# A change to a kernel

A Trainium2 kernel in raw Bass. Each change is traced through the code before it is run; then its result is given, and at the end why.

## The inputs

From the reference program:

~~~python
D_MODEL = 1024
BATCH = 1
SEQ = 256
DEPTH = 2
GRID_W = 64
CTX_LEN = 256
N_MIXERS = 2
N_MOD = 9
D_FF = 2816
GMLP_D_FF = 6 * D_MODEL
GMLP_HALF = GMLP_D_FF // 2
CHUNK = 128
GMLP_GROUPS = 8
HEAD_DIM = 128
N_HEADS = D_MODEL // HEAD_DIM
N_KV_HEADS = 2
Q_DIM = N_HEADS * HEAD_DIM
KV_DIM = N_KV_HEADS * HEAD_DIM
ROPE_THETA = 10000.0
Q_BLOCK = 128
LN_EPS = 1e-5
RMS_EPS = 1e-6
ALPHA = (2.0 * DEPTH) ** 0.25
BETA = (8.0 * DEPTH) ** -0.25
N_A = (DEPTH + 1) // 2
N_B = DEPTH // 2
EPS = 1e-6
NEG_INF = -1e30
HEAD_DIM_2 = 64
ATT_HEADS = 8
ATT_WIDTH = ATT_HEADS * HEAD_DIM_2
MOBA_BLOCK = 256
MOBA_TOPK = 3
MOBA_Q_CHUNK = 32
CONV_WIDTH = 256
CONV_GROUPS = 4
CONV_KERNEL = 31
GLA_HEADS = 4
GLA_DK = 64
GLA_DV = 64
GLA_KWIDTH = GLA_HEADS * GLA_DK
GLA_VWIDTH = GLA_HEADS * GLA_DV
GLA_GATE_RANK = 16
GLA_TAU = 16.0
GLA_CHUNK = 64
MIX_WIDTH = ATT_WIDTH + CONV_WIDTH + GLA_VWIDTH
FFN_RES = 0.5
_drawn_inputs = setup_inputs
def setup_inputs(seed=0):
    out = dict(first_inputs(seed))
    for name, value in second_inputs(seed + 1).items():
        if name != "x":
            out[name + "_2"] = value
    return out
def setup_inputs(seed=0):
    import zlib
    import numpy as np
    out = dict(_drawn_inputs(seed))
    spreads = {}
    factors = {'ctx': 4.063,
     'b_mod': 3.234,
     'gmlp_ln_g': 8.0,
     'gmlp_ln_b': 8.0,
     'gmlp_b_s': 8.0,
     'attn_q_norm': 8.0,
     'attn_k_norm': 8.0,
     'ffn1_norm_2': 5.497,
     'mix_norm_2': 3.299,
     'q_norm_2': 8.0,
     'k_norm_2': 8.0,
     'conv_b_2': 8.0,
     'conv_norm_g_2': 19.009,
     'conv_norm_b_2': 49.742,
     'gla_gate_b_2': 7.935,
     'gla_out_norm_2': 7.383,
     'ffn2_norm_2': 5.323}
    for name, (base, spread) in spreads.items():
        noise = np.random.default_rng([zlib.crc32(name.encode()), seed]).standard_normal(out[name].shape)
        drawn = base * np.exp(spread * noise) if base else spread * noise
        out[name] = __import__('jax').numpy.asarray(drawn.astype(out[name].dtype))
    for name, factor in factors.items():
        out[name] = (out[name] * factor).astype(out[name].dtype)
    return out
~~~

## The kernel

This version passes the check below. Parts that the changes do not touch are left out, as marked.

~~~python
from contextlib import ExitStack
import numpy as np
import concourse.bass as bass
from concourse import mybir
P = 128
B2 = 6
F32 = mybir.dt.float32
F32R = mybir.dt.float32r
I32 = mybir.dt.int32
ALU = mybir.AluOpType
ACT = mybir.ActivationFunctionType
AX = mybir.AxisListType
D = 1024
# ... lines 14 to 23 left out
GM_FIRST = 4
SG_GROUPS = 8
HEADS, KV_HEADS, HD = 8, 2, 128
QKV = (HEADS + 2 * KV_HEADS) * HD
M_HEADS, M_HD = 8, 64
G_HEADS, G_D = 4, 64
IN_W = 3088
CONV_K = 31
ALPHA = (2.0 * DEPTH) ** 0.25
LN_EPS, RMS_EPS = 1e-5, 1e-6
NEG = -1e30
FIRST = 2
ROUND = 1.5 * 2.0 ** 23
TURN = (6.28125, 0.0019350051879882812, 3.019915981956753e-07)
PI_BELOW = 3.1415925
CW = 256
LAST_TAKEN, LAST_LOADED = (0, 1, 3, 5), (0, 2, 4, 5)
# ... lines 41 to 47 stand in the diff
TWO_LOADS = {True: (5, 6, 7, 7, 8, 9, 9, 10, 11, 11, 12, 12), False: (3, 4, 5, 6, 7, 8, 9, 9, 10, 11, 11, 12)}
TWO_COLUMNS = {True: (7, 10), False: (6, 10)}
NEXT_MODS, NEXT_LOADS, NEXT_COLUMNS = (2, 2, 3, 3, 4, 4, 5, 5), (3, 3, 5, 5, 6, 6, 7, 7), (5, 7)
FF_COLUMNS = (10, 18)
NATURAL, MIXED = tuple(range(8)), (0, 1, 4, 5, 6, 7, 2, 3)
MIX_TAPS = (0, 0, 0, 6, 12, 18, 24, 31, 31, 31, 31, 31)
MIX_POOL_TAPS, MIX_DVE_TAPS = (7, 10, 24), (24, 28, 31)
def plan():
    subs = []
    for l in range(DEPTH):
        both = (0, 1)
        last = l == DEPTH - 1
        mixer = "attn" if l % 2 else "gmlp"
        subs.append(dict(block=1, layer=l, kind="ffn", part=0, streams=both, post=both))
        subs.append(dict(block=1, layer=l, kind=mixer, part=1, streams=both, post=(0,) if last else both))
        subs.append(dict(block=1, layer=l, kind="ffn", part=2, streams=(0,) if last else both,
                         post=(0,) if last else both))
    for l in range(DEPTH):
        for part, kind in enumerate(("ffn", "mix", "ffn")):
            subs.append(dict(block=2, layer=l, kind=kind, part=part, streams=(0,), post=(0,)))
    n = dict(unit=FIRST, inq=FIRST, h=FIRST, sg=0, group=0, half=0, pre=0, tr=0, mix=0, tile=0, hi=0, sqa=0, sqp=0)
    for i, s in enumerate(subs):
        s["i"] = i
        s.update({"n_" + k: v for k, v in n.items()})
        ns = len(s["streams"])
        n["pre"] += ns
        if s["block"] == 2:
            s["m"] = i - B2
            s["order"] = MIXED if s["kind"] == "mix" else NATURAL
# ... lines 77 to 115 left out
class Stages:
    def __init__(self, sem, names):
        self.sem, self.names, self.at = sem, names.split(), 0
    def done(self, name, ins):
        self.skip(name)
        ins.then_inc(self.sem, 1)
    def skip(self, name):
        assert self.names[self.at] == name, (name, self.names[self.at])
        self.at = (self.at + 1) % len(self.names)
    def wait(self, eng, name, turn):
        eng.wait_ge(self.sem, turn * len(self.names) + self.names.index(name) + 1)
class Steps:
    def __init__(self, eng, sem, start=0):
        self.eng, self.sem, self.n, self.loop = eng, sem, start, None
# ... lines 130 to 136 left out
    def wait(self, n):
        self.eng.wait_ge(self.sem, self.value(n))
# ... lines 139 to 147 left out
def program(nc, ins, out, subs):
    u_end = subs[-1]["n_unit"] + dict(ffn=33, gmlp=36, attn=10, mix=16)[subs[-1]["kind"]]
    with ExitStack() as ctx:
        def sb(name, shape, dt=F32):
            return ctx.enter_context(nc.sbuf_tensor(name, shape, dt))
        def sem(name):
            return ctx.enter_context(nc.semaphore(name))
# ... lines 155 to 198 left out
        xh2, xl2, qt_t, kt_t, qeo, sc_t, states = alias(
            ("xh2", [P, KD, XS], F32R), ("xl2", [P, KD, XS], F32R), ("qt_t", [P, 2, T], F32), ("kt_t", [P, 2, T], F32),
            ("qeo", [P, 2, 2, T], F32), ("sc_t", [P, 8, P], F32), ("states", [P, 2, 3, P], F32))
        _, pt0, pt1 = alias(("before_pt0", [P, 2 * KD * XS], F32), ("pt0", [P, 2, 4, T], F32), ("pt1", [P, 2, 4, P], F32))
        p_b, p_c = ht[:].rearrange("p a (h q) -> p (a h) q", h=2), sg[:].rearrange("p a (h q) -> p (a h) q", h=4)
# ... lines 204 to 237 left out
        _, p_a = alias(("before_p_a", [P, TT * (3072 + D + 256)], F32), ("p_a", [P, 4, T], F32))
# ... lines 239 to 274 left out
        x_ready, xt_ready = sem("x_ready"), sem("xt_ready")
        hi_ready, lo_ready = sem("hi_ready"), sem("lo_ready")
# ... lines 277 to 286 left out
        col_full = sem("col_full")
        gain_full, gain_used = sem("gain_full"), sem("gain_used")
        in_full, x_full, ident_ready, svec_ready = sem("in_full"), sem("x_full"), sem("ident_ready"), sem("svec_ready")
        vstep, pstep, astep = sem("vstep"), sem("pstep"), sem("astep")
        out_full = sem("out_full")
        ws_full, wst_ps, wst_ready = sem("ws_full"), sem("wst_ps"), sem("wst_ready")
        gm_full, vg_ready, sgu_ps = sem("gm_full"), sem("vg_ready"), sem("sgu_ps")
        gm_ht, by_free = sem("gm_ht"), sem("by_free")
        att_full = sem("att_full")
        AA = Stages(sem("attention_act"), "sq_k sq_0 kt sq_1 sq_2 qt_0 sq_3 qt_1 exp_0 qt_2 exp_1 ptc_0 exp_2 hi_0 ptc_1 exp_3 hi_1 "
                                          "ptc_2 exp_4 hi_2 qt_3 ptc_3 exp_5 hi_3 ptc_4 exp_6 hi_4 ptc_5 exp_7 hi_5 ptc_6 hi_6 "
                                          "ptc_7 hi_7")
        AV = Stages(sem("attention_dve"), "sum_k k_turned sum_0 q_0 sum_1 sum_2 q_1 q_2 max_0 sum_3 norm_0 max_1 norm_1 "
                                          "max_2 q_3 lo_0 norm_2 max_3 lo_1 norm_3 max_4 lo_2 norm_4 max_5 lo_3 norm_5 max_6 lo_4 "
                                          "norm_6 max_7 lo_5 norm_7 lo_6 lo_7")
        AP_ = Stages(sem("attention_pe"), "k_t q_0 s_0 q_1 q_2 s_1 pt_0 s_2 pv_0 pt_1 s_3 pv_1 pt_2 s_4 pv_2 q_3 pt_3 s_5 pv_3 "
# ... lines 303 to 312 stand in the diff
        def mod_of(s):
            w, b = ("w_mod", "b_mod") if s["block"] == 1 else ("ada_w_2", "ada_b_2")
            return ins[w][s["layer"]].rearrange("(p j) n -> p j n", j=KD), ins[b], 3 * D * s["part"]
        def conds(s):
            return (0, 1)[:len(s["streams"])]
        def ffn_w(s):
            l = s["layer"]
            if s["block"] == 1:
                return ins["ffn_w_in"][l, s["part"] // 2], ins["ffn_w_out"][l, s["part"] // 2]
            n = "ffn1" if s["part"] == 0 else "ffn2"
            return ins[n + "_w_in_2"][l], ins[n + "_w_out_2"][l]
        def mods_taken(per, j, i):
            if per == 8:
                at = LAST_TAKEN if isinstance(i, int) and i == 2 else (0, 2, 4, 6)
                return [(i, q) for q in range(4) if at[q] == j]
            return [(i, q) for q in ((0, 1), (2,), (3,), ())[j]] if per == 4 else [(j // 2, 2 * (j % 2) + q) for q in (0, 1)]
        def mods_loaded(per, j, i):
# ... lines 330 to 367 left out
        def order_in(s):
            return NATURAL if s["i"] == B2 else subs[s["i"] - 1]["order"]
# ... lines 370 to 391 left out
        def _(sp):
# ... lines 393 to 462 left out
            for s in subs:
# ... lines 464 to 524 left out
                elif s["kind"] == "mix":
                    w_in = ins["mix_w_in_2"][s["layer"]].rearrange("(k p) n -> p k n", p=P)
                    w_out = ins["mix_w_out_2"][s["layer"]].rearrange("(m p) n -> p m n", p=P)
                    for idx in range(16):
# ... lines 529 to 532 left out
                        else:
                            m = 2 * MIX_OUT[idx - 12]
# ... lines 535 to 544 left out
        def _(pool):
# ... lines 546 to 606 left out
            for s in subs:
# ... lines 608 to 665 left out
                elif s["kind"] == "mix":
# ... lines 667 to 670 left out
                    MA.wait(pool, "ch_t", s["n_mix"])
# ... lines 672 to 686 left out
                    MV.wait(pool, "taps", s["n_mix"])
# ... lines 688 to 695 left out
        def _(act):
            steps = Steps(act, astep)
            def split_next(u, i=0, each=0):
                slot = (u + 1) % 2
                act.wait_ge(wraw_full[slot], i * (16 * each) + 32 * ((u + 1) // 2 + 1))
                act.wait_ge(w_used, i * each + u)
                act.activation(wh[:, slot], wraw[:, slot], ACT.Copy).then_inc(whi_done, 1)
# ... lines 703 to 751 left out
            for s in subs:
# ... lines 753 to 827 left out
                    def unit(i, split=True):
                        if i and split:
                            split_next(u0 + i)
                        if i < 6:
                            act.wait_ge(w_used, u0 + i + 1)
                            at = ATT_UNITS[i] * CW
                            if i < 2:
                                for k, to in enumerate((ql[:, :, at:at + CW], kvc[:, :, i * CW:(i + 1) * CW])):
                                    op = act.activation(to, ps[:, 2 * i + k].rearrange("p (t c) -> p t c", t=TT), ACT.Copy)
                            else:
                                op = act.activation(ql[:, :, at:at + CW], ps[:, i % 2].rearrange("p (t c) -> p t c", t=TT), ACT.Copy)
                            op.then_inc(pair_free, 1)
                            act.wait_ge(pair_free, q0 + i + 2)
# ... lines 841 to 896 left out
                elif s["kind"] == "mix":
                    u0, q0, turn = s["n_unit"], s["n_inq"], s["n_mix"]
                    def stage(name, ins_):
                        MA.done(name, ins_)
                        MA.wait(act, name, turn)
                    def unit(i, split=True):
                        if i == 0:
                            act.wait_ge(mix_full, 160 * (turn + 1) + 32)
                            MA.done("cgh", act.activation(cgh, cg_raw, ACT.Copy))
                        if split:
                            split_next(u0 + i)
                        if i < 12:
                            act.wait_ge(w_used, u0 + i + 1)
                            at = MIX_UNITS[i] * CW
                            src = ps[:, i % 2].rearrange("p (t c) -> p t c", t=TT)
                            if i == 1:
                                stage("sig", act.activation(hx[:], src, ACT.Sigmoid))
                                act.sem_inc(pair_free, 1)
                            elif i == 11:
                                stage("silu", act.activation(gg[:], src, ACT.Silu))
                                act.sem_inc(pair_free, 1)
                            else:
                                act.activation(proj[:, :, at:at + CW], src, ACT.Copy).then_inc(pair_free, 1)
                        if i in (2, 5, 6):
                            split_next(u0 + i + 1)
                        if i < 10:
                            taps(MIX_TAPS[i], MIX_TAPS[i + 1])
                    def taps(start, end):
                        for n in range(start, end):
                            if n == 0:
                                MP.wait(act, "h_t", turn)
# ... lines 928 to 937 left out
                    def exps(name, b, to, first):
                        MV.wait(act, "max_" + name, turn)
                        heads, keys = to.shape[1], to.shape[2]
                        for i in range(heads):
                            op = act.activation(to[:, i], ps[:, b + i // (heads // 2), i % (heads // 2) * keys:(i % (heads // 2) + 1) * keys],
                                                ACT.Exp, bias=negm[:, first + i:first + i + 1],
                                                accum_out=den[:, 0, first + i:first + i + 1])
                        MA.done("exp_" + name, op)
                    def high(name, chunk, banks):
                        n = 2 * len(banks)
                        MA.done("hi_" + name, act.activation(
                            xh2[:, chunk:chunk + n, 0:T],
                            ps[:, banks[0]:banks[0] + len(banks)].rearrange("p a (c q) -> p (a c) q", q=T), ACT.Copy))
# ... lines 951 to 957 left out
                    MV.wait(act, "absz", turn)
# ... lines 959 to 963 left out
                    MP.wait(act, "sums", turn)
                    sums = [ps[:, b].rearrange("p (t c) -> p t c", t=TT) for b in (4, 5)]
                    act.activation(e1[:], sums[0], ACT.Exp, scale=1.0 / 16.0)
                    act.activation(e2[:], sums[0], ACT.Exp, scale=-1.0 / 16.0)
                    act.activation(e3[:], sums[1], ACT.Exp, scale=1.0 / 16.0)
                    stage("decays", act.activation(decay, ps[:, 6, 64:72], ACT.Exp, scale=1.0 / 16.0))
                    unit(5)
                    MV.wait(act, "sum_q", turn)
# ... lines 972 to 975 left out
                    MP.wait(act, "heads", turn)
                    stage("q2", act.activation(q2.rearrange("p a b -> p (a b)"), ps[:, 2:4].rearrange("p a b -> p (a b)"), ACT.Copy))
                    unit(8, False)
                    MP.wait(act, "qk_t", turn)
# ... lines 980 to 984 left out
                    MP.wait(act, "o", turn)
                    stage("o_copy", act.activation(om[:, :, 768:1024], ps[:, 6].rearrange("p (t c) -> p t c", t=TT), ACT.Copy))
                    stage("o_sq", act.activation(hx[:], om[:, :, 768:1024], ACT.Square))
                    exps("c", 2, p_c, 0)
                    split_next(u0 + 11)
                    exps("b", 4, p_b, 8)
                    act.activation(table_scrap[:, 0:1], ones[:, 0:1], ACT.Silu)
                    unit(11, False)
                    act.activation(table_scrap[:, 1:2], ones[:, 0:1], ACT.Exp)
                    MP.wait(act, "omt", turn)
                    high("gla", 6, (6,))
                    exps("a", 0, p_a[:], 12)
                    act.activation(table_scrap[:, 2:3], ones[:, 0:1], ACT.Silu)
                    MP.wait(act, "pt_c", turn)
                    MA.done("pt_c", act.activation(pt0[:, :, :, 0:P], ps[:, 2:4].rearrange("p r (h q) -> p r h q", h=4), ACT.Copy))
                    unit(12)
# ... lines 1001 to 1013 stand in the diff
                    arrive(nxt)
            for n in range(8):
                act.wait_ge(fin_tr, n + 1)
                act.activation(x[:, 1, :, n * P:(n + 1) * P], ps[:, n, 0:T].rearrange("p (t f) -> p t f", t=TT), ACT.Copy)\
                    .then_inc(out_ready, 1)
        @block.vector
        def _(dve):
            steps = Steps(dve, vstep)
            steps.link(dve.memset(st[:], 0.0))
            dve.sem_inc(wlo_done, FIRST + 1)
            dve.sem_inc(pair_free, FIRST + 1)
            dve.sem_inc(h_ready, FIRST + 1)
            dve.sem_inc(w_used, FIRST)
            dve.sem_inc(mod_used, 2 + 8)
            steps.link(dve.memset(biasrow[:], 0.0))
            dve.sem_inc(bias_used, 1 + 2)
# ... lines 1030 to 1061 left out
            def split_next(u, i=0, each=0):
                slot = (u + 1) % 2
                dve.wait_ge(whi_done, i * each + (u + 2))
                dve.tensor_tensor(wl[:, slot], wraw[:, slot], wh[:, slot].bitcast(F32), ALU.subtract)\
                    .then_inc(wlo_done, 1)
# ... lines 1067 to 1105 left out
            def split_input(r, c):
                for half in range(2):
                    dve.wait_ge(pre_hi, 2 * r + 1 + half)
                    at = slice(4 * half, 4 * half + 4)
# ... lines 1110 to 1240 left out
            def arrive(s, nxt):
# ... lines 1242 to 1262 left out
                for n in range(9):
                    if n < 8:
                        j = NATURAL[n]
# ... lines 1266 to 1282 left out
            def ask_factors(sums, d):
                steps.link(dve.tensor_scalar(sums, sums, 1.0 / d, RMS_EPS, ALU.mult, ALU.add))
# ... lines 1285 to 1324 left out
            for s in subs:
# ... lines 1326 to 1445 left out
                elif s["kind"] == "gmlp":
                    u0, q0 = s["n_unit"], s["n_inq"]
                    def stats(idx, j, i):
# ... lines 1449 to 1453 left out
                    for i in range(GM_UNITS):
# ... lines 1455 to 1460 left out
                        stats(i, i % 2, 0)
# ... lines 1462 to 1525 left out
                elif s["kind"] == "attn":
# ... lines 1527 to 1530 left out
                    def unit(i):
                        split_next(u0 + i)
                    def sums(name, squares, to):
# ... lines 1534 to 1536 left out
                    def turn(a, factor, g, done):
                        heads = a.rearrange("p t (h d) -> p t h d", d=HD)
                        steps.link(dve.tensor_tensor(heads, heads, factor.rearrange("p (t h) -> p t h", t=TT).unsqueeze(3)
                                                     .broadcast_to([P, TT, 2, HD]), ALU.mult))
                        lo, hi = heads[:, :, :, 0:64], heads[:, :, :, 64:128]
# ... lines 1542 to 1554 left out
                    def query_sums(u):
                        sums("%d" % u, tm1[:, 2 + u % 2].rearrange("p (n d) -> p n d", d=HD), nrm1[:, 4 * u:4 * u + 4])
# ... lines 1557 to 1564 left out
                    def normalise(h):
                        AA.wait(dve, "exp_%d" % h, 0)
                        part = den[:, 1, 2 * h:2 * h + 2]
                        steps.link(dve.reciprocal(part, den[:, 0, 2 * h:2 * h + 2]))
                        for t in range(TT):
                            p = (sg, ht)[h % 2][:, t]
                            op = dve.tensor_scalar(p, p, part[:, t:t + 1], None, ALU.mult)
                        AV.done("norm_%d" % h, op)
# ... lines 1573 to 1582 left out
                    sums("k", tm1[:, 0:2].rearrange("p a (n d) -> p (a n) d", d=HD), k_part)
# ... lines 1584 to 1600 left out
                    normalise(0)
                    maximum(1)
                    normalise(1)
                    for h in range(HEADS):
# ... lines 1605 to 1617 left out
                        if h + 2 < HEADS:
                            normalise(h + 2)
# ... lines 1620 to 1627 left out
                elif s["kind"] == "mix":
                    u0, q0, turn = s["n_unit"], s["n_inq"], s["n_mix"]
                    def stage(name, ins_):
                        MV.done(name, ins_)
                        MV.wait(dve, name, turn)
                    def unit(i):
                        if i < 15:
                            split_next(u0 + i)
                        modulation(i)
# ... lines 1637 to 1665 left out
                    def sum_squares(g):
                        MA.wait(dve, "sq_" + "qk"[g], turn)
# ... lines 1668 to 1670 left out
                    def turn_heads(g):
                        dve.wait_ge(rstd_ready, n_power[0])
                        a = proj[:, :, g * 512:(g + 1) * 512]
                        heads = a.rearrange("p t (h d) -> p t h d", h=M_HEADS)
                        steps.link(dve.tensor_tensor(heads, heads, (factor_q, factor_k)[g].unsqueeze(3).broadcast_to([P, TT, M_HEADS, M_HD]),
                                                     ALU.mult))
                        lo, hi = heads[:, :, :, 0:32], heads[:, :, :, 32:64]
# ... lines 1678 to 1685 left out
                    def maximum(name, b, heads, first):
                        MP.wait(dve, "s_" + name, turn)
                        MV.done("max_" + name, dve.tensor_reduce(
                            negm[:, first:first + heads], ps[:, b:b + 2].rearrange("p a (h k) -> p (a h) k", h=heads // 2),
                            axis=AX.X, op=ALU.max, negate=True))
                    def normalise(name, to, first):
                        MA.wait(dve, "exp_" + name, turn)
                        heads, keys = to.shape[1], to.shape[2]
                        part = den[:, 1, first:first + heads]
                        steps.link(dve.reciprocal(part, den[:, 0, first:first + heads]))
                        MV.done("norm_" + name, dve.tensor_tensor(to, to, part.unsqueeze(2).broadcast_to([P, heads, keys]), ALU.mult))
                    def low(name, chunk, banks):
                        n = 2 * len(banks)
                        MA.wait(dve, "hi_" + name, turn)
                        MV.done("lo_" + name, dve.tensor_tensor(
                            xl2[:, chunk:chunk + n, 0:T],
                            ps[:, banks[0]:banks[0] + len(banks)].rearrange("p a (c q) -> p (a c) q", q=T),
                            xh2[:, chunk:chunk + n, 0:T].bitcast(F32), ALU.subtract))
                    def turned_weights(name, b, pairs):
                        MP.wait(dve, "pt_" + name, turn)
                        dve.tensor_copy(pt0[:, :, pairs, P:2 * P], ps[:, b].rearrange("p (r h q) -> p r h q", r=2, h=2))
                        MV.done("pt_" + name, dve.tensor_copy(pt1[:, :, pairs], ps[:, b + 1].rearrange("p (r h q) -> p r h q", r=2, h=2)))
                    dve.wait_ge(mix_full, 160 * (turn + 1) + 32)
                    MG.wait(dve, "masks", turn)
                    MA.wait(dve, "cgh", turn)
# ... lines 1711 to 1717 left out
                    MP.wait(dve, "cg", turn)
                    stage("cg_t", dve.tensor_copy(cg_t[0:16], ps[0:16, 2, 0:T]))
                    evacuated(0)
                    MA.wait(dve, "sig", turn)
# ... lines 1722 to 1724 left out
                    MP.wait(dve, "z", turn)
# ... lines 1726 to 1730 left out
                    MA.wait(dve, "softplus", turn)
# ... lines 1732 to 1743 left out
                    MA.wait(dve, "decays", turn)
# ... lines 1745 to 1755 left out
                    MP.wait(dve, "heads", turn)
                    stage("k2", dve.tensor_copy(k2.rearrange("p a b -> p (a b)"), ps[:, 4:6].rearrange("p a b -> p (a b)")))
                    MP.wait(dve, "qk_t", turn)
                    MG.wait(dve, "zeroed", turn)
                    dve.tensor_copy(kt_t[:].rearrange("p a b -> p (a b)"), ps[:, 3])
                    MA.wait(dve, "qt_t", turn)
# ... lines 1762 to 1768 left out
                    MP.wait(dve, "scores", turn)
                    dve.tensor_tensor(sc_t[:], ps[:, 4:6].rearrange("p a (b c) -> p (a b) c", c=P),
                                      tri.unsqueeze(1).broadcast_to([P, TT * G_HEADS, P]), ALU.mult)
                    both = [slice(64 * r, 64 * r + 64) for r in range(2)]
# ... lines 1773 to 1790 left out
                    MA.wait(dve, "o_sq", turn)
                    o_c = om[:, :, 768:1024]
                    groups = nrm_g.rearrange("p (t h) -> p t h", t=TT)
                    steps.link(dve.reduce_sum(groups, hx[:].rearrange("p t (h d) -> p t h d", h=G_HEADS), axis=AX.X))
                    ask_factors(nrm_g, G_D)
                    maximum("b", 4, 4, 8)
                    dve.wait_ge(rstd_ready, n_power[0])
                    o_heads = o_c.rearrange("p t (h d) -> p t h d", h=G_HEADS)
                    steps.link(dve.tensor_tensor(o_heads, o_heads, groups.unsqueeze(3).broadcast_to([P, TT, G_HEADS, G_D]), ALU.mult))
                    steps.link(dve.tensor_tensor(o_heads, o_heads, out_norm.unsqueeze(1).unsqueeze(1).broadcast_to([P, TT, G_HEADS, G_D]),
                                                 ALU.mult))
                    normalise("c", p_c, 0)
                    split_next(u0 + 11)
                    MP.wait(dve, "conv", turn)
                    stage("conv_c", dve.tensor_copy(ctok.rearrange("p a b -> p (a b)"), ps[:, 7]))
                    grp = ctok.rearrange("p t (g c) -> p (t g) c", c=64)
                    MA.wait(dve, "silu", turn)
# ... lines 1808 to 1813 stand in the diff
                    for g in range(8):
                        m = steps.mark(dve.bn_aggr(hmv[:, g], hst[:, g]))
                    steps.wait(m)
                    steps.link(dve.tensor_scalar(hrs, hmv[:, :, 1], RMS_EPS, None, ALU.add))
# ... lines 1818 to 1825 stand in the diff
                        last = dve.tensor_tensor(ctok, ctok, conv_norm[:, j].unsqueeze(1).broadcast_to([P, TT, 256]), op)
# ... lines 1827 to 1837 stand in the diff
                    modulation(13)
                if s["block"] == 1 and not two(nxt):
                    layer_norm(0)
                    if s["kind"] == "attn":
                        split_next(nxt["n_unit"] - 1)
                elif s["block"] == 2:
                    arrive(s, nxt)
        @block.tensor
        def _(pe):
            def parts(w_hi, w_lo, x_hi, x_lo):
                return (w_hi, x_hi), (w_lo, x_hi), (w_hi, x_lo)
            def columns(s, sec, bank=4, at=0, start=True):
                pe.wait_ge(mod_used, sec * 4 + (12 * s["i"] + 6))
                for c in conds(s):
                    for k in range(KD):
                        m = pe.matmul(ps[:, bank, at + c * KD + k:at + c * KD + k + 1], acc[:, c, k * P:(k + 1) * P],
                                      ones[:, 0:1], start=start, stop=True, skip_group_check=not start)
# ... lines 1855 to 1919 left out
            def features(slot, bank, r, tokens, width, ask=True, between=None):
                for k in range(KD):
                    if ask and k == KD // 2 and r == 0:
                        pe.wait_ge(pre_ready, 2 * n_input[0])
                    at = slice(k * CW + r * P, k * CW + (r + 1) * P)
# ... lines 1925 to 1929 left out
            def features_phase(n, u0, q0, width, per, mods=None):
                def body(idx, j, i):
# ... lines 1932 to 1934 left out
                    for r in range(2):
                        m = features(slot, 2 * pair + r, r, slice(0, width), width)
# ... lines 1937 to 1940 left out
            def token_tile(slot, to, at, ready=None, between=None):
                def terms(k):
                    w = slice(k * CW, (k + 1) * CW)
# ... lines 1944 to 1952 left out
            def features_of(slot, bank, r, c, ready=None):
                tokens = slice(c * T, (c + 1) * T)
                def terms(k):
                    at = slice(k * CW + r * P, k * CW + (r + 1) * P)
# ... lines 1957 to 1963 left out
            def out_pair(u, chunk0, ready, nxt, halves=None):
                for c in range(2):
                    for i in range(2):
# ... lines 1967 to 1970 left out
                        for t in range(TT * c, TT * c + TT):
                            if c == i == 1 and t == 2 * TT - 1:
                                transposes(nxt, 0)
                            for kk in range(2):
                                chunk = chunk0 + 2 * i + kk
                                at = slice(chunk * 2 * T + t * P, chunk * 2 * T + (t + 1) * P)
                                x_hi, x_lo = halves(chunk, t) if halves else (hh[:, at], hl[:, at])
                                for half in range(2):
                                    w = slice(kk * D + half * 512, kk * D + (half + 1) * 512)
# ... lines 1980 to 1986 left out
            def out_unit(u, count, width, bank0, chunk0, ready, start=False, stop=False, halves=None, late=None):
# ... lines 1988 to 1990 left out
                for n, t in enumerate(late[0] if late else range(width // P)):
                    if late and n == TT:
                        late[1]()
                    for kk in range(2):
                        at = slice((chunk0 + kk) * width + t * P, (chunk0 + kk) * width + (t + 1) * P)
                        x_hi, x_lo = halves(chunk0 + kk, t) if halves else (hh[:, at], hl[:, at])
                        for half in range(2):
                            w = slice(kk * D + half * 512, kk * D + (half + 1) * 512)
# ... lines 1999 to 2010 left out
            def input_halves(chunk, t):
                return tuple(w[:, chunk, t * P:(t + 1) * P] for w in now)
            pe.wait_ge(ident_ready, 2)
            pe.wait_ge(svec_ready, 1)
            cs = slice(2, 3) if subs[0]["block"] == 2 else slice(0, 2)
# ... lines 2016 to 2045 left out
            for s in subs:
# ... lines 2047 to 2061 left out
                if s["kind"] == "ffn" and s["block"] == 2:
# ... lines 2063 to 2069 left out
                    for i in range(KF):
# ... lines 2071 to 2073 left out
                        for r in range(2):
                            for n, k in enumerate(order):
                                if i == r == 0:
                                    pe.wait_ge(lo_ready, 8 * s["m"] + n + 1)
                                at = slice(k * CW + r * P, k * CW + (r + 1) * P)
# ... lines 2079 to 2087 left out
                    for i in range(KF // 2):
# ... lines 2089 to 2096 left out
                        for n, j in enumerate((4, 5, 6, 7, 0, 1, 2, 3) if i == 0 else s["order"]):
                            if i == 0 and n == 4:
                                pe.wait_ge(pair_free, q0 + KF + 1)
                            for kk in range(2):
                                w = slice(kk * D + j * P, kk * D + (j + 1) * P)
                                h = slice((2 * i + kk) * T, (2 * i + kk + 1) * T)
# ... lines 2103 to 2110 left out
                elif s["kind"] == "ffn":
# ... lines 2112 to 2114 left out
                    for g, n in enumerate(s["groups"]):
                        if both and g == 0:
# ... lines 2117 to 2122 left out
                            for i in range(2, n):
# ... lines 2124 to 2126 left out
                                for r in range(2):
                                    m = features((u0 + i) % 2, 2 * (i % 2) + r, r, slice(0, W), W, False,
# ... lines 2129 to 2132 left out
                        elif s["i"] == 3:
                            pe.wait_ge(y_half, s["n_half"] + g)
                            for i in range(n):
# ... lines 2136 to 2138 left out
                                for r in range(2):
                                    m = features((u0 + i) % 2, 2 * ((s["n_inq"] + m0 + i) % 2) + r, r, slice(0, W), W, False,
# ... lines 2141 to 2157 left out
                elif s["kind"] == "gmlp":
                    u0, q0 = s["n_unit"], s["n_inq"]
                    def tokens_of(i, streams, ready=None, sec=None):
                        for c in streams:
                            for t in range(TT):
                                m = token_tile((u0 + i) % 2, ps[:, 2 * (i % 2) + c, t * CW:(t + 1) * CW],
                                               slice((c * TT + t) * P, (c * TT + t + 1) * P), None if t else ready,
# ... lines 2165 to 2175 left out
                    for g, n in enumerate((GM_FIRST, GM_UNITS - GM_FIRST)):
                        pe.wait_ge(y_half, s["n_half"] + g)
                        for i in range(first, first + n):
# ... lines 2179 to 2181 left out
                            for r in range(2):
                                m = features(u1 % 2, 2 * pair + r, r, slice(0, 2 * T), 2 * T, False)
# ... lines 2184 to 2206 left out
                elif s["kind"] == "attn":
                    u0, q0 = s["n_unit"], s["n_inq"]
                    def unit(i):
                        pe.wait_ge(wlo_done, u0 + i + 2)
                        pe.wait_ge(pair_free, q0 + i)
                        for t in range(TT):
                            m = token_tile((u0 + i) % 2, ps[:, i % 2, t * CW:(t + 1) * CW], slice(t * P, (t + 1) * P))
                        m.then_inc(w_used, 1)
                    def key_part(i, c, ready):
                        for t in range(TT):
                            m = token_tile((u0 + i) % 2, ps[:, 2 * i + c, t * CW:(t + 1) * CW],
                                           slice((c * TT + t) * P, (c * TT + t + 1) * P), None if t else ready)
# ... lines 2219 to 2230 left out
                    def scores(h):
# ... lines 2232 to 2266 left out
                    def out(j):
                        out_unit(u0 + 6 + j, u0 + 6 + j, T, 0, 2 * j, lambda: AV.wait(pe, "lo_%d" % (2 * j + 1), 0), j == 0, j == 3,
                                 lambda chunk, t: [w[:, chunk, T + t * P:T + (t + 1) * P] for w in (xh, xl)])
# ... lines 2270 to 2281 left out
                    scores(0)
                    turn_queries(1)
                    turn_queries(2)
                    scores(1)
                    for h in range(HEADS):
                        turn_weights(h)
                        if h + 2 < HEADS:
                            scores(h + 2)
# ... lines 2290 to 2297 left out
                elif s["kind"] == "mix":
                    u0, q0, turn = s["n_unit"], s["n_inq"], s["n_mix"]
                    def unit(i):
                        pe.wait_ge(wlo_done, u0 + i + 2)
                        pe.wait_ge(pair_free, q0 + i)
                        if i == 0:
                            for k in range(KD):
                                pe.wait_ge(lo_ready, 8 * s["m"] + k + 1)
                                w = slice(k * CW, (k + 1) * CW)
                                for t in range(TT):
                                    at = slice(t * P, (t + 1) * P)
                                    for p, (b, a) in enumerate(parts(wh[:, u0 % 2, w], wl[:, u0 % 2, w], xh2[:, k, at], xl2[:, k, at])):
                                        m = pe.matmul(ps[:, 0, t * CW:(t + 1) * CW], a, b, start=k == t == p == 0,
                                                      stop=k == KD - 1 and p == 2, skip_group_check=True)
                        else:
                            for t in range(TT):
                                m = token_tile((u0 + i) % 2, ps[:, i % 2, t * CW:(t + 1) * CW], slice(t * P, (t + 1) * P))
                        m.then_inc(w_used, 1)
                    def evacuated(i):
                        pe.wait_ge(pair_free, q0 + i + 2)
                    def taps(i):
                        if i == 3:
                            MA.wait(pe, "ch_t", turn)
# ... lines 2321 to 2325 left out
                    def weights(t, pairs, b):
                        for i, pair in enumerate(pairs):
                            keys = (t + 1) * P
                            for r in range(2):
                                row = slice(64 * r, 64 * r + 64)
                                pe.matmul(ps[:, b + r, i * keys:(i + 1) * keys], q2[row, pair, t * P:(t + 1) * P], k2[row, pair, 0:keys],
                                          start=True, stop=False)
                            for r in range(2):
                                m = pe.matmul(ps[:, b + r, (i + 1) * keys - P:(i + 1) * keys], ident[:], causal, start=False, stop=True)
                        return m
                    def turn_weights(src, b):
                        heads, keys = src.shape[1], src.shape[2]
                        for i in range(heads):
                            for c in range(keys // P):
                                n = c * heads + i
                                m = pe.transpose(ps[:, b + n // 4, n % 4 * P:(n % 4 + 1) * P], src[:, i, c * P:(c + 1) * P], ident[:])
                        return m
# ... lines 2343 to 2349 stand in the diff
                                for p, (a, b) in enumerate(parts(wh[:, u % 2, w], wl[:, u % 2, w], xh2[:, c, 0:T], xl2[:, c, 0:T])):
                                    m = pe.matmul(ps[:, 4 + j // 2, j % 2 * T:(j % 2 + 1) * T], a, b,
                                                  start=i == kk == p == 0 and j % 2 == 0, stop=i == 3 and kk == 1 and p == 2,
                                                  skip_group_check=True)
                            if i == 3 and n % 2 and n < 7:
                                m.then_inc(y_tile, 1)
                        m.then_inc(w_used, 1)
                    def outputs_turned(col, b):
                        for c in range(2):
                            for t in range(TT):
                                m = pe.transpose(ps[:, b, c * T + t * P:c * T + (t + 1) * P], om[:, t, col + c * P:col + (c + 1) * P], ident[:])
                        return m
                    for n, j in enumerate(NATURAL):
                        pe.wait_ge(sq_act, s["n_sqa"] + n + 1)
                        for t in range(TT):
                            m = pe.matmul(ps[:, 0, t:t + 1], sq[:, j, t * P:(t + 1) * P], ones[:, 0:1], start=n == t == 0, stop=n == 7,
                                          skip_group_check=True)
# ... lines 2367 to 2371 left out
                    MV.wait(pe, "cgl", turn)
                    for k in range(KD):
                        w = slice(k * 16, (k + 1) * 16)
                        for p, (a, b) in enumerate(parts(cgh[:, w], cgl[:, w], xh2[:, k, 0:T], xl2[:, k, 0:T])):
                            m = pe.matmul(ps[0:16, 2, 0:T], a, b, start=k == p == 0, stop=k == KD - 1 and p == 2)
                    MP.done("cg", m)
                    unit(1)
                    unit(2)
                    MV.wait(pe, "cg_t", turn)
# ... lines 2381 to 2383 left out
                    MP.done("z", m)
                    MV.wait(pe, "h", turn)
# ... lines 2386 to 2389 left out
                    MP.done("h_t", m)
# ... lines 2391 to 2393 left out
                    MV.wait(pe, "g", turn)
# ... lines 2395 to 2401 left out
                    MP.done("sums", m)
                    taps(4)
                    unit(5)
                    MA.wait(pe, "decays", turn)
# ... lines 2406 to 2411 left out
                    MA.wait(pe, "decays", turn)
                    MV.wait(pe, "k_turned", turn)
# ... lines 2414 to 2419 left out
                    MP.done("heads", m)
                    unit(8)
                    taps(8)
                    MV.wait(pe, "qk", turn)
                    MA.wait(pe, "q2", turn)
# ... lines 2425 to 2429 left out
                    MP.done("qk_t", m)
                    unit(9)
                    taps(9)
                    MA.wait(pe, "qt_t", turn)
                    MV.wait(pe, "kt_t", turn)
                    evacuated(8)
                    for t in range(TT):
                        for pair in range(2):
                            for r in range(2):
                                row = slice(64 * r, 64 * r + 64)
# ... lines 2440 to 2445 left out
                    MP.done("scores", m)
# ... lines 2447 to 2450 left out
                    MV.wait(pe, "states", turn)
# ... lines 2452 to 2461 left out
                    MP.done("o", m)
                    MV.wait(pe, "k2", turn)
                    MP.done("s_c", weights(0, range(4), 2))
                    MP.done("s_b", weights(1, (2, 3), 4))
                    MA.wait(pe, "cacc", turn)
                    MG.wait(pe, "cacc", turn)
                    for cc in range(2):
                        for t in range(TT):
                            m = pe.transpose(ps[:, 7, t * T + cc * P:t * T + (cc + 1) * P], cacc[:, cc, t * P:(t + 1) * P], ident[:])
                    MP.done("conv", m)
                    unit(11)
                    evacuated(11)
                    MP.done("s_a", weights(1, (0, 1), 0))
                    MV.wait(pe, "oc", turn)
                    MP.done("omt", outputs_turned(768, 6))
                    MV.wait(pe, "norm_c", turn)
                    MP.done("pt_c", turn_weights(p_c, 2))
                    MA.wait(pe, "exp_b", turn)
                    MV.wait(pe, "conv_c", turn)
                    out(0)
                    MA.wait(pe, "pt_c", turn)
                    MV.wait(pe, "norm_b", turn)
                    MP.done("pt_b", turn_weights(p_b, 2))
# ... lines 2485 to 2492 stand in the diff
                        for r in range(2):
                            h, row = 2 * pair + r, slice(64 * r, 64 * r + 64)
                            to = ps[row, pair // 2]
                            at = pair % 2 * T
                            pe.matmul(to[:, at:at + T], proj[:, 0, 1024 + h * M_HD:1024 + (h + 1) * M_HD], pt0[:, r, pair],
                                      start=True, stop=False, skip_group_check=True)
# ... lines 2499 to 2506 stand in the diff
                for t in range(TT):
                    m = pe.transpose(ps[:, n, t * P:(t + 1) * P], xT[:, n, t * P:(t + 1) * P], ident[:])
                m.then_inc(fin_tr, 1)
_INS = ("x", "c", "ctx", "c_ctx", "w_mod", "b_mod", "ln_g", "ln_b", "ffn_w_in", "ffn_w_out", "gmlp_w_in", "gmlp_ln_g",
        "gmlp_ln_b", "gmlp_w_s", "gmlp_b_s", "gmlp_w_out", "attn_w_qkv", "attn_q_norm", "attn_k_norm", "attn_w_o",
        "c_2", "positions_2", "ada_w_2", "ada_b_2", "ffn1_norm_2", "ffn1_w_in_2", "ffn1_w_out_2", "mix_norm_2",
        "mix_w_in_2", "q_norm_2", "k_norm_2", "conv_w_2", "conv_b_2", "conv_norm_g_2", "conv_norm_b_2",
        "gla_gate_w_2", "gla_gate_b_2", "gla_out_norm_2", "mix_w_out_2", "ffn2_norm_2", "ffn2_w_in_2", "ffn2_w_out_2")
def rope_constants():
    quarter = HD // 4
    freqs = (10000.0 ** (-np.arange(quarter) / quarter)).astype(np.float32)
    t = np.arange(T)
    ang = np.concatenate([(t // 64).astype(np.float32)[:, None] * freqs, (t % 64).astype(np.float32)[:, None] * freqs], -1)
    inv = np.float32(1.0) / (10000.0 ** (np.arange(0, M_HD, 2) / M_HD)).astype(np.float32)
    return (np.stack([np.cos(ang), np.sin(ang)]).astype(np.float32), inv.astype(np.float32)[None])
def kernel(**inputs):
    import concourse.bacc as bacc
# ... lines 2524 to 2533 left out
~~~

## The check

Each version is built for the chip and then run in the instruction-level simulator with its race detector on. The run must end, and the outputs must be finite and agree with the reference within bounds. A version can fail by a data race, a semaphore race, a deadlock, NaN or inf, wrong values, a read of memory that it has not written, or a refusal by the build. The simulator fills memory that was never written with NaN and refuses most reads of bytes that still belong to an earlier tile.

## Change 1, to the kernel above

~~~diff
--- before.py
+++ after.py
@@ -41,7 +41,7 @@
 ATT_UNITS = (4, 5, 0, 1, 2, 3)
 ATT_MODS, ATT_LOADS = (1, 3, 5, 6), (5, 5, 9, 9)
 MIX_UNITS = (6, 7, 0, 1, 2, 3, 8, 9, 10, 4, 5, 11)
-MIX_OUT = (3, 2, 0, 1)
+MIX_OUT = (3, 0, 1, 2)
 MIX_MODS = (1, 2, 3, 4, 5, 6, 7, 8, 9, 10, 12, 13)
 FF_MODS = (2, 4, 6, 8, 10, 12, 14, 16, 18, 20, 22, 24)
 TWO_MODS = {True: (4, 4, 5, 5, 6, 7, 7, 8, 9, 10, 10, 11), False: (2, 3, 3, 4, 5, 6, 7, 7, 8, 9, 10, 11)}
@@ -303,10 +303,10 @@
                                           "pt_4 s_6 pv_4 pt_5 s_7 pv_5 pt_6 pv_6 pt_7 pv_7")
         mix_full, ang_ready, rope2_ready = sem("mix_full"), sem("ang_ready"), sem("rope2_ready")
         MA = Stages(sem("mix_act"), "cgh sig ch_t softplus sq_q decays sq_k q2 qt_t cacc o_copy o_sq exp_c exp_b silu hi_gla exp_a "
-                                    "pt_c pt_b conv hi_conv hi_att")
+                                    "pt_c pt_b hi_att conv hi_conv")
         MV = Stages(sem("mix_dve"), "cgl cg_t h absz g sum_q q_turned sum_k k_turned qk k2 kt_t states taps max_c max_b norm_c "
-                                    "conv_c oc max_a lo_gla stats norm_b norm_a o_conv pt_a lo_conv lo_att")
-        MP = Stages(sem("mix_pe"), "cg z h_t sums heads qk_t scores o s_c s_b conv s_a omt pt_c pt_b pt_a convt pv")
+                                    "conv_c oc max_a lo_gla norm_b norm_a pt_a lo_att stats o_conv lo_conv")
+        MP = Stages(sem("mix_pe"), "cg z h_t sums heads qk_t scores o s_c s_b conv s_a omt pt_c pt_b pt_a pv convt")
         MG = Stages(sem("mix_pool"), "masks zeroed cacc")
         tap_ready, tap_used = sem("tap_ready"), sem("tap_used")
         block = ctx.enter_context(nc.Block())
@@ -1001,13 +1001,13 @@
                     MP.wait(act, "pt_b", turn)
                     act.activation(pt0[:, :, 2:4, P:2 * P], ps[:, 2].rearrange("p (r h q) -> p r h q", r=2, h=2), ACT.Copy)
                     MA.done("pt_b", act.activation(pt1[:, :, 2:4], ps[:, 3].rearrange("p (r h q) -> p r h q", r=2, h=2), ACT.Copy))
+                    MP.wait(act, "pv", turn)
+                    high("att", 0, (0, 1))
+                    unit(13)
                     MV.wait(act, "o_conv", turn)
                     stage("conv", act.activation(om[:, :, 512:768], ctok, ACT.Silu))
                     MP.wait(act, "convt", turn)
                     high("conv", 4, (2,))
-                    unit(13)
-                    MP.wait(act, "pv", turn)
-                    high("att", 0, (0, 1))
                     unit(14)
                     unit(15)
                 if nxt and s["block"] == 2:
@@ -1808,6 +1808,11 @@
                     stage("oc", dve.tensor_tensor(o_c, o_c, gg[:], ALU.mult))
                     maximum("a", 0, 4, 12)
                     low("gla", 6, (6,))
+                    normalise("b", p_b, 8)
+                    normalise("a", p_a[:], 12)
+                    split_next(u0 + 12)
+                    turned_weights("a", 0, slice(0, 2))
+                    low("att", 0, (0, 1))
                     for g in range(8):
                         m = steps.mark(dve.bn_stats(hst[:, g], grp[:, g]))
                     steps.wait(m)
@@ -1818,8 +1823,6 @@
                     dve.sem_inc(var_ready, 1)
                     n_power[0] += 1
                     stage("stats", dve.tensor_tensor(grp, grp, hmv[:, :, 0:1].broadcast_to([P, 8, 64]), ALU.subtract))
-                    normalise("b", p_b, 8)
-                    normalise("a", p_a[:], 12)
                     dve.wait_ge(rstd_ready, n_power[0])
                     steps.link(dve.tensor_tensor(grp, grp, hrs.unsqueeze(2).broadcast_to([P, 8, 64]), ALU.mult))
                     for j, op in enumerate((ALU.mult, ALU.add)):
@@ -1827,11 +1830,8 @@
                         if j == 0:
                             steps.link(last)
                     stage("o_conv", last)
-                    turned_weights("a", 0, slice(0, 2))
-                    split_next(u0 + 12)
+                    split_next(u0 + 13)
                     low("conv", 4, (2,))
-                    split_next(u0 + 13)
-                    low("att", 0, (0, 1))
                     modulation(10)
                     split_next(u0 + 14)
                     modulation(12)
@@ -2343,7 +2343,7 @@
                     def out(i):
                         u = u0 + 12 + i
                         pe.wait_ge(wlo_done, u + 2)
-                        MV.wait(pe, ("lo_gla", "lo_conv", "lo_att", "lo_att")[i], turn)
+                        MV.wait(pe, ("lo_gla", "lo_att", "lo_att", "lo_conv")[i], turn)
                         for n, j in enumerate(s["order"]):
                             for kk in range(2):
                                 c, w = 2 * MIX_OUT[i] + kk, slice(kk * D + j * P, kk * D + (j + 1) * P)
@@ -2485,8 +2485,6 @@
                     MV.wait(pe, "norm_a", turn)
                     MP.done("pt_a", turn_weights(p_a[:], 0))
                     MA.wait(pe, "pt_b", turn)
-                    MA.wait(pe, "conv", turn)
-                    MP.done("convt", outputs_turned(512, 2))
                     MV.wait(pe, "pt_a", turn)
                     evacuated(10)
                     for pair in range(4):
@@ -2499,8 +2497,11 @@
                             m = pe.matmul(to[:, at + P:at + T], proj[:, 1, 1024 + h * M_HD:1024 + (h + 1) * M_HD], pt1[:, r, pair],
                                           start=False, stop=True, skip_group_check=True)
                     MP.done("pv", m)
-                    for i in range(1, 4):
-                        out(i)
+                    out(1)
+                    out(2)
+                    MA.wait(pe, "conv", turn)
+                    MP.done("convt", outputs_turned(512, 2))
+                    out(3)
                     columns(nxt, 2, 3)
             for n in range(8):
                 pe.wait_ge(xt_ready, 8 * (subs[-1]["m"] + 1) + n + 1)
~~~

### Trace

1. The diff in order.
 - `MIX_OUT`: (3,2,0,1) becomes (3,0,1,2), changing chunk pairs of `xh2`/`xl2` and the `w_out` rows.
 - `MA`, `MV`, `MP` name lists: hi_att moves before conv; norm_b, norm_a, pt_a, lo_att before stats; pv before convt.
 - ACT: `high("att")` and `unit(13)` move before the o_conv wait (banks 0, 1, `xh2` chunks 0:4, `whi_done`).
 - DVE: two normalises, `split_next(u0+12)`, `turned_weights("a")` and `low("att")` move before `bn_stats`; `split_next(u0+13)` moves before `low("conv")`.
 - PE `out`: the tuple of lo_ waits changes.
 - PE: the conv wait and the transposes into bank 2 move from before pv to after `out(2)`.

2. Do the name lists match the issue order? `Stages.done` asserts this. ACT issues pt_c, pt_b, hi_att, conv, hi_conv, which is the new tail. DVE issues oc, max_a, lo_gla, norm_b, norm_a, pt_a, lo_att, stats, o_conv, lo_conv. PE issues s_a, omt, pt_c, pt_b, pt_a, pv, convt. All three agree and list lengths are unchanged, so `turn * len` still holds for turn 1.

3. Do chunks and weights pair up? `c = 2 * MIX_OUT[i] + kk`: i=0 gives 6,7 (gla), i=1 gives 0,1, i=2 gives 2,3, i=3 gives 4,5 (conv). The waits are lo_gla, lo_att, lo_att, lo_conv. `high("att", 0, (0, 1))` has n=4, so chunks 0:4 are covered. SP uses `m = 2 * MIX_OUT[idx - 12]`, the same table. Accumulation starts at i=0 and stops at i=3; the new order only permutes a sum. This pairing is right.

4. Weight counters. PE `out(i)` waits `wlo_done >= u0+12+i+2`. Start is FIRST+1 = 3 at u0 = 2, unit 0 needs 4, so `split_next(u)` brings it to u+3. Hence out(0) needs split 11, out(1) split 12, out(2) split 13, out(3) split 14.
 - Split 12 on DVE needs `whi_done >= u0+14`, given by ACT `unit(12)`, which follows pt_c and waits `w_used >= u0+12` (unit 11 finished). Slot reuse is safe.
 - Split 13: ACT `unit(13)` waits `w_used >= u0+13`, i.e. out(0) done. PE issued out(0) before pt_b, so it is reached.
 - Split 14: ACT waits for out(1); split 15 waits for out(2). Both precede on PE without needing later ACT work.

5. Is there a cycle among three engines? DVE after lo_gla: norm_b needs exp_b; norm_a needs exp_a, which ACT gives after hi_gla, which needs only omt. DVE split 12 needs ACT past pt_c, which needs PE pt_c behind norm_c. pt_a needs PE out(0) (lo_gla, conv_c, split 11: all earlier on DVE), norm_b, norm_a. PE pv needs MA pt_b and MV pt_a. ACT hi_att needs pv. DVE lo_att needs hi_att. Then stats and o_conv run.
 Could out(2), now ahead of convt, be stuck? It needs DVE split 13, which stands after o_conv but before `low("conv")`. `low("conv")` needs hi_conv, which needs convt, behind out(2) on PE. Since split 13 was moved ahead of `low("conv")`, there is no circle. ACT is waiting at o_conv with unit(13) already issued, so `whi_done` is supplied. ACT `unit(14)` stands after hi_conv, and only out(3) needs it. DVE split 14 follows lo_conv and modulation(10). Closed.

6. Loads: modulation(10) now follows out(2). It already stood behind split 13, so unit 14's weights already had to be loaded before it; no new load comes first. SP's lines for modulation loads are left out, but the printed dependency set adds no load.

7. Pool: `var_ready` arrives later, while `n_power` order stays sum_q, sum_k, nrm_g, hrs. Nothing among the steps moved ahead waits on a Pool result. Pool's own lines are left out.

8. PSUM. Banks 0, 1: s_a is read by max_a and exp_a; PE's wait on norm_a, after exp_a, guards the transposes. DVE reads them at pt_a; PE waits pt_a before pv. ACT then DVE read them at hi_att and lo_att, and PE touches them no more before out(1) passes lo_att. Bank 2: ACT copies pt_b from 2 and 3; PE waits pt_b before pv, hence before convt. hi_conv then lo_conv read bank 2 while PE writes banks 4 to 7; out(3) waits lo_conv, then `columns(nxt, 2, 3)` uses bank 3. The Trainium skill makes two engines on one bank and quadrant at once an error; these waits keep them apart.

9. SBUF: may `xh2` 0:4 be overwritten sooner? Its input readers end with PE's unit 11, before pv. out(0) reads only chunks 6,7. Does `ctok` alias those bytes? conv_c may write `ctok` while unit 11 still reads `xh2`/`xl2`, with no wait between, so an overlap would already have been a race. `pt0`/`pt1` sit behind `before_pt0`, a pad of 2*KD*XS floats, past both. ACT writes `pt0` at pt_c and pt_b while `ctok` is live; DVE's part formerly ran unordered beside ACT's conv read of `ctok`, so no overlap there.

10. The remaining alias question is `hst`, `hmv`, `hrs`: they used to be written before lo_att and are now written after it. If they lay in `xl2` chunks 0:4 they would spoil lo_att. Their declarations are left out, so nothing printed supports that overlap.

11. `om[:, :, 512:768]` is now written after pv; convt waits conv, and `stage` makes ACT wait on its own increment. `proj` values are read by pv before that. DVE self-ordering: `bn_stats` reads `ctok` after the conv_c stage wait; `steps.link` covers the reciprocals; pt_a and lo_att outputs go only to PE, through MV. The skill warns that DVE order alone does not make a read after write safe; no moved line relies on it.

12. Weighing: list order, counters, banks and wait graph agree. The riskiest new dependency is out(2) before convt, closed by `split_next(u0 + 13)` standing before `low("conv", 4, (2,))` and by `unit(13)` ahead of the o_conv wait. What remains is unseen placement of small tensors and unseen waits. The forecast is a pass.

Verdict before the run: it passes the check (chance of passing: 84 in 100).

### Result

The version failed with a data race.

~~~text
RaceCondition: Single-core race (core 0)
WRITE(xh2) without proper synchronization with prior op READ(xh2) which is PE instruction #12623, but this WRITE is only synchronized with PE instructions through #12603.
Prior Instruction I-21862 :  PE Matmult out=[dt.float32@ps_set+2816:[[4096, 128], [1, 256]]] in=[dt.float32r@xh2_set+1088:[[2176, 128], [1, 256]], dt.float32r@wl_set+384:[[4096, 128], [1, 128]]] start_tensor_calc=False stop_tensor_calc=False tile_size=(128, 128) tile_position=(0, 0) 
Current Instruction I-4417 : ACT Activation wait:S[xt_ready]>=19 out=[dt.float32r@xh2_set+1088:[[2176, 128], [1, 256]]] in=[dt.float32@x_set+1024:[[4096, 128], [1, 256]], 0, dt.float32@prea_set+4:[[16, 128], [1, 1]], 0] func=ActivationFunctionType.Copy  update:S[hi_ready]++1
~~~

## Trying a fix

Row step 2176/8 gives 272 elements per chunk, so `xh2_set+1088` is chunk 4. PE instruction #12623 reads it for bank 5, second half: `out(3)`, j=3, the last tile of `MIXED`. ACT's write, behind `xt_ready>=19` = 8*2+3, is the next sublayer's third tile, `MIXED[2]` = 4; PE is known only through #12603. `y_tile` rises after each pair of tiles, so arrival overwrites early chunks while `out(3)` continues. Formerly `MIX_OUT` ended in 1: chunks 2, 3, last in `MIXED`. `MIX_OUT = (3, 0, 1, 2)` makes the late readers use 4, 5. A repair can let 4, 5 arrive last, for `xl2` likewise. Ending `MIXED` with them keeps conv last and every `y_tile` increment; a late wait would remove the overlap.

~~~diff
--- before.py
+++ after.py
@@ -50,5 +50,5 @@
 NEXT_MODS, NEXT_LOADS, NEXT_COLUMNS = (2, 2, 3, 3, 4, 4, 5, 5), (3, 3, 5, 5, 6, 6, 7, 7), (5, 7)
 FF_COLUMNS = (10, 18)
-NATURAL, MIXED = tuple(range(8)), (0, 1, 4, 5, 6, 7, 2, 3)
+NATURAL, MIXED = tuple(range(8)), (0, 1, 2, 3, 6, 7, 4, 5)
 MIX_TAPS = (0, 0, 0, 6, 12, 18, 24, 31, 31, 31, 31, 31)
 MIX_POOL_TAPS, MIX_DVE_TAPS = (7, 10, 24), (24, 28, 31)
~~~

Chunks 0 to 3 and 6, 7 have no reader left once `out(3)` runs, and chunks 4, 5 now arrive only after its last tiles. Pairs of tiles still share one bank, so the `y_tile` counts and the `start` flags hold. PE and the plan read the order from `MIXED`. The risk is a left-out arrival line that assumes the old order or the old bank sequence; likely there is none, since such lines would index `s["order"]` or call `order_in`. Chance of passing: 85 in 100.

The patched version passed the check.

The run confirms the patch in the simulator; it was not run on a chip. It cures the fault, gives up no part of the change and keeps every printed `y_tile` increment. The cause says that `y_tile` "rises after each pair of tiles", but `n < 7` gives no increment after the last pair. The forecast guessed that the left-out arrival lines follow `MIXED`; the pass agrees with that. No second place to mend shows.

## Why change 1 failed

The message sets the rule: a write to `xh2` must be ordered after the last PE read of those bytes. Before the change, the last unit read the two chunks that the output order finishes last, and that match was the protection.

The condition `n < 7` puts the last `y_tile` release at n=5. The only later increment printed in `out(3)` is `w_used`, on its last matmul. Likely the last pair of tiles is released there, after every read of its chunks. Completion of tile 4 alone at n=6 would not be enough, because j=5 at n=7 still reads chunk 4.

A chip is open to the same race: the Trainium skill's overview says engines run in parallel and synchronize only through semaphores. No run on a chip is shown, so wrong values there are not demonstrated.

The trace in hindsight. Step 9 went wrong. It asked whether "`xh2` 0:4" could be overwritten sooner, and so treated only `high("att", 0, (0, 1))` as a writer. It never asked who writes chunks 4 and 5 after `out(3)` begins reading them.

Step 3 closed the permutation as "only permutes a sum". It thereby assumed that the unit order touches nothing else.

The printed lines gave the warning. `for n, j in enumerate(s["order"])` with `if i == 3 and n % 2 and n < 7` releases tiles while the last unit still runs, and `arrive(nxt)` follows on ACT. Setting `MIX_OUT` beside `MIXED` would have shown that the two no longer end in the same chunks.

Step 8 is wrong on one point, which did not cause the failure. It says that PE writes banks 4 to 7 while hi_conv and lo_conv read bank 2, but PE then stands at the waits of `out(3)`, which directly follows convt. The counters in step 4 and the wait graph in step 5 recount correctly. The patched version keeps that stage order.

To carry over. When a change permutes the units of a matmul whose output tiles are released early and overwrite its own operand buffer, check that every write to a chunk is ordered after the last matmul that reads it. One way is to let the chunks of the last unit be the last tiles in the output order, with their release after that unit's last read; a later wait before the write would also do.
